# A change to a kernel

A Trainium2 kernel in raw Bass. Each change is traced through the code before it is run; then its result is given, and at the end why.

## The inputs

From the reference program:

~~~python
D_MODEL = 1024
BATCH = 1
SEQ = 256
DEPTH = 2
N_MIXERS = 2
N_HGRN_LAYERS = (DEPTH + 1) // 2
N_DSA_LAYERS = DEPTH // 2
HGRN_EXPAND = 128
HGRN_HEADS = D_MODEL // HGRN_EXPAND
HGRN_DK = HGRN_EXPAND
HGRN_DV = D_MODEL // HGRN_HEADS
HGRN_CHUNK = 32
ATT_HEADS = 16
ATT_HEAD_DIM = D_MODEL // ATT_HEADS
ATT_KV_HEADS = 2
ATT_GROUP = ATT_HEADS // ATT_KV_HEADS
IDX_HEADS = 8
IDX_HEAD_DIM = 64
TOPK_MAX = 256
Q_BLOCK = 128
DSA_SPLITS = (ATT_HEADS * ATT_HEAD_DIM, ATT_KV_HEADS * ATT_HEAD_DIM, ATT_KV_HEADS * ATT_HEAD_DIM,
              IDX_HEADS * IDX_HEAD_DIM, IDX_HEAD_DIM, IDX_HEADS)
DSA_IN_WIDTH = sum(DSA_SPLITS)
REL_BUCKETS = 32
REL_MAX_DIST = 128
D_FF = 2816
CONV_WIDTH = 3
EPS = 1e-6
NEG_BIG = -1e30
TINY = 1e-30
N_EVEN = (DEPTH + 1) // 2
N_ODD = DEPTH // 2
N_NORMS = 6
D_FF_2 = ((8 * D_MODEL // 3 + 127) // 128) * 128
FFN_RES = 0.5
SB_HEADS = 8
SB_HEAD_DIM = 64
SB_WIDTH = SB_HEADS * SB_HEAD_DIM
SB_BLOCK = 128
CONV_CH = D_MODEL // 2
def setup_inputs(seed=0):
    out = dict(first_inputs(seed))
    for name, value in second_inputs(seed + 1).items():
        if name != "x":
            out[name + "_2"] = value
    return out
def setup_inputs(seed=0):
    import zlib
    import numpy as np
    out = dict(_drawn_inputs(seed))
    spreads = {}
    factors = {'gla_b_gate_2': 8.0}
    for name, (base, spread) in spreads.items():
        noise = np.random.default_rng([zlib.crc32(name.encode()), seed]).standard_normal(out[name].shape)
        drawn = base * np.exp(spread * noise) if base else spread * noise
        out[name] = __import__('jax').numpy.asarray(drawn.astype(out[name].dtype))
    for name, factor in factors.items():
        out[name] = (out[name] * factor).astype(out[name].dtype)
    return out
~~~

## The kernel

This version passes the check below. Parts that the changes do not touch are left out, as marked.

~~~python
from contextlib import ExitStack
import math
import numpy as np
import concourse.bass as bass
from concourse import mybir
F32 = mybir.dt.float32
F32R = mybir.dt.float32r
BF16 = mybir.dt.bfloat16
U8 = mybir.dt.uint8
ALU = mybir.AluOpType
ACT = mybir.ActivationFunctionType
AX_X = mybir.AxisListType.X
P = 128
D = 1024
SEQ = 256
NTB = SEQ // P
NK = D // P
FF = 2816
SLAB = 256
# ... lines 20 to 46 left out
EACH = [slice(c, c + 1, 1) for c in range(NK)]
PAIRS = [slice(c, c + 2, 1) for c in range(0, NK, 2)]
# ... lines 49 to 53 left out
WIDE = 2 * SLAB
HALF_K = NK // 2
# ... lines 56 to 58 left out
HGRN_OUT, DSA_OUT, HYB_OUT, GLA_OUT = (2, 3, 0, 1), (0, 1, 2, 3), (0, 1, 2, 3), (1, 2, 3, 0)
# ... lines 60 to 63 left out
def shape_constants():
# ... lines 65 to 80 left out
    for n, m in enumerate(LEVELS):
# ... lines 82 to 84 left out
def group_of(groups, k):
    return next(n for n, g in enumerate(groups) if k in range(NK)[g])
# ... lines 87 to 104 left out
def build(nc, A, out):
    with ExitStack() as ctx:
# ... lines 107 to 113 left out
        h = sb("h", [P, NTB, D])
        x_pair = sb("x_pair", [P, NK, 2, SEQ], F32R)
        x_hi, x_lo = x_pair[:, :, 0, :], x_pair[:, :, 1, :]
        xn = sb("xn", [P, NTB, D])
# ... lines 118 to 124 left out
        ps = ctx.enter_context(nc.psum_tensor("ps", [P, 8, 512], F32))
# ... lines 126 to 205 left out
        xn_ready, turned, x_hi_done, x_ready = sem("xn_ready"), sem("turned"), sem("x_hi_done"), sem("x_ready")
# ... lines 207 to 212 left out
        half_done, y_half = sem("half_done"), sem("y_half")
# ... lines 214 to 241 left out
        def raw_cols(s, a=0, n=SLAB):
            return raw[s][:, :].rearrange("p (c n) -> p c n", c=NK)[:, :, a:a + n]
        def raw_rows(s):
            return raw[s][:, :].rearrange("p (c n) -> p c n", c=2)
        def wide_slab(w, c0, part):
            return w[part * 512:part * 512 + 512, bass.ds(c0, WIDE)].rearrange("(c p) n -> p c n", p=P)
        def raw_wide(s):
            return raw[s][:, :].rearrange("p (c n) -> p c n", c=HALF_K)
# ... lines 250 to 261 left out
        DSA_K, DSA_V, DSA_QI, DSA_KI, DSA_W = 1024, 1152, 1280, 1792, 1856
# ... lines 263 to 298 left out
        first_x = words(4096, NK * SEQ).rearrange("p (k t) -> p k t", t=SEQ)
# ... lines 300 to 303 left out
        def turned_chunks(tb, g, base=4):
            a = tb * 2 + g.start % 2
            return ps[:, base + g.start // 2, :].rearrange("p (c t) -> p c t", t=P)[:, a:a + g.stop - g.start, :]
# ... lines 307 to 312 left out
        def _(sp):
# ... lines 314 to 326 left out
            def load_four_wide(w, c0, n):
                with sp.Fori(0, n) as i:
                    for s in range(RING):
                        sp.wait_ge(slab_ready[s], i + (ring.uses[s] + 1))
                        sp.dma_start(raw_wide(s), wide_slab(w, i * (RING * SLAB) + (c0 + s // 2 * WIDE), s % 2))\
# ... lines 332 to 334 left out
            def load_wide_pair(w, c0, pair):
                for part, s in enumerate(pair):
# ... lines 337 to 382 left out
            for s in range(RING):
                load(s, [(raw_cols(s), col_slab(hgrn_in, D + s * SLAB))])
# ... lines 385 to 392 left out
            load_four_wide(hgrn_in, 2 * D, 2)
# ... lines 394 to 401 left out
            k0, k1 = (dsa_in[:, DSA_K + 64 * j:DSA_K + 64 * j + 64].rearrange("(c p) n -> p c n", p=P) for j in range(2))
            for s, part in DSA_QUERIES[:2]:
                load(s, [(raw_cols(s), col_slab(dsa_in, part * SLAB))])
            load(DSA_KEYS, [(raw_cols(DSA_KEYS, 64 * j, 64), k) for j, k in enumerate([k0, k0, k1, k1])])
            for s, part in DSA_QUERIES[2:]:
                load(s, [(raw_cols(s), col_slab(dsa_in, part * SLAB))])
            load_out(dsa_out, DSA_OUT, DSA_OUT[1:] + DSA_OUT[:1])
# ... lines 409 to 418 left out
            for j, col0 in enumerate(GLA_REST):
                load((3 + j) % RING, [(raw_cols((3 + j) % RING), col_slab(gla_in, col0 * SLAB))])
            for j, pair in enumerate(GLA_PAIRS):
                load_wide_pair(gla_in, 6 * SLAB + j * WIDE, pair)
# ... lines 423 to 429 left out
        def _(pool):
# ... lines 431 to 456 left out
            for s, n in enumerate((3, 2, 2, 2)):
# ... lines 458 to 481 left out
        def _(act):
# ... lines 483 to 511 left out
            def evacuate(s, dst, scale=1.0, func=ACT.Copy, bank=None):
                act.wait_ge(slab_used[s], ring.uses[s] + 1)
                ins = act.activation(dst, ps[:, 4 + s if bank is None else bank, :], func, scale=scale).then_inc(proj_free[s], 1)
                made[s] += 1
                return ins
            def evacuate_pair(pair, dst, func=ACT.Copy, banks=None):
                act.wait_ge(slab_used[pair[1]], ring.uses[pair[1]] + 1)
                for tb, s in enumerate(pair):
                    src = ps[:, 4 + s if banks is None else banks[tb], :].rearrange("p (j c) -> p j c", j=2)
# ... lines 521 to 533 left out
            def square_part(tb, part, times):
                act.wait_ge((h_half, h_ready)[part], times)
                square_half(tb, part, h[:, tb, part * 512:part * 512 + 512], D ** -0.5)
# ... lines 537 to 542 left out
            def square_first(tb):
                act.wait_ge(x_in[tb], 16)
                for part in range(2):
                    square_half(tb, part, h[:, tb, part * 512:part * 512 + 512], D ** -0.5)
                root_of_sum(tb)
            def product_half(tb, last, half, part):
                if part == 0:
                    act.wait_ge(y_half, want(y_half))
# ... lines 551 to 554 left out
                square_half(tb, part, ps[:, 2 * tb + part, :], (2.0 if half else 1.0) * D ** -0.5)
# ... lines 556 to 559 left out
            def split_block(tb, groups, gains, base=4, at={}):
                before = want(turned, NK // 2) - NK // 2
                for g, gain in zip(groups, gains):
# ... lines 563 to 565 left out
                    act.activation(block_chunks(x_hi, tb, g), turned_chunks(tb, g, base), ACT.Copy, scale=gain).then_inc(x_hi_done, 1)
            def split_normed(tb, name, i, at={}):
                split_block(tb, EACH, [col(name, i * NK + c) for c in range(NK)], 4, at)
            def split_first(g):
                act.wait_ge(x_whole, g.stop)
                act.activation(x_hi[:, g, :], first_x[:, g, :], ACT.Copy).then_inc(x_hi_done, 1)
            def ffn(conv, f_conv, f):
# ... lines 573 to 584 left out
                def up_done(b, i):
                    if i is None:
# ... lines 587 to 591 left out
                def start_gate(b, i, odd):
                    up_done(b, i)
                    i = 0 if i is None else i
# ... lines 595 to 627 left out
                def split(b, i, last):
# ... lines 629 to 634 left out
                    dst = x_hi if last else g_hi
# ... lines 636 to 698 left out
            want(turned, NK)
# ... lines 700 to 705 left out
            def linear_attention(H, values, gates, groups, gains):
# ... lines 707 to 716 left out
                for tb in range(NTB):
# ... lines 718 to 721 left out
                    act.activation(head_std[:, tb * H:tb * H + H], head_ssq[:, tb * H:tb * H + H], ACT.Sqrt, scale=H / D,
# ... lines 723 to 744 left out
            def fetch_gain(src):
                act.dma_start(gain_row, src.unsqueeze(0).broadcast_to([P, D])).then_inc(gain_in, 16)
            def normed_ffn(f, norm, updates, conv=False, f_conv=0, after_out=True, last=None, half=False, gain=None, first=True):
                a, b_, c_, _ = FFN_SLOTS[f]
                if last is not None:
                    square_product(0, last, half)
                square_h(0, updates)
                if after_out and first:
# ... lines 753 to 755 left out
                    if last is not None:
# ... lines 757 to 768 left out
                if gain is not None:
# ... lines 770 to 773 left out
            want(y_half, 4 * NTB)
# ... lines 775 to 836 left out
            for l in range(2):
# ... lines 838 to 851 left out
                if l == 0:
# ... lines 853 to 855 left out
                    def attended_high(b):
                        act.wait_ge(sb_pv, 4 * b + 4)
                        act.activation(x_hi[:, 2 * b:2 * b + 2, :], ps[:, VALUE_BANK, :].rearrange("p (c t) -> p c t", t=SEQ), ACT.Copy)\
                            .then_inc(x_hi_done, 1)
# ... lines 860 to 879 left out
                    evacuate_pair((0, 1), hyb["v"], banks=(0, 1))
# ... lines 881 to 906 left out
                    def conv_high(c):
                        act.wait_ge(cv_silu, c + 1)
                        act.activation(x_hi[:, 4 + c, :], hyb["cs"][:, c, :], ACT.Copy).then_inc(x_hi_done, 1)
# ... lines 910 to 919 left out
                else:
# ... lines 921 to 923 left out
                    evacuate_pair((0, 1), la["v"][:, 0:2, :], banks=(0, 1))
# ... lines 925 to 942 left out
                    linear_attention(GLA_HEADS, [(GLA_PAIRS[0], 2)], [(GLA_PAIRS[1], 0), (GLA_PAIRS[2], 2)], EACH,
                                     [col("gla_norm_g_2", c % 2) for c in range(NK)])
# ... lines 945 to 955 left out
        def _(dve):
# ... lines 957 to 965 left out
            def copy_product(s, at, parts=(P, 512), scale=1.0, bank=None):
# ... lines 967 to 969 left out
                dst, src = arena[0:parts[0], at:at + parts[1]], ps[0:parts[0], 4 + s if bank is None else bank, 0:parts[1]]
# ... lines 971 to 990 left out
            def split_block(tb, groups, gains, base=4, at={}):
                for g, gain in zip(groups, gains):
                    if g.start in at:
                        at[g.start]()
                    if g.start % 2 == 0:
                        dve.wait_ge(x_hi_done, want(x_hi_done, 2 // (g.stop - g.start)))
                    dve.scalar_tensor_tensor(block_chunks(x_lo, tb, g), turned_chunks(tb, g, base), gain,
                                             block_chunks(x_hi, tb, g).bitcast(F32), ALU.mult, ALU.subtract).then_inc(x_ready, 1)
            def split_normed(tb, name, i, at={}):
                split_block(tb, EACH, [col(name, i * NK + c) for c in range(NK)], 4, at)
            def whole_first(k):
                dve.wait_ge(turned, NK // 2 + k // 2 + 1)
                dve.tensor_scalar(by_block(first_x[:, k, :]), turned_chunk(k), col("attn_norm", k), None, ALU.mult)\
                    .then_inc(x_whole, 1)
            def split_first(g):
                dve.wait_ge(x_hi_done, want(x_hi_done))
                dve.wait_ge(x_whole, g.stop)
                dve.tensor_tensor(x_lo[:, g, :], first_x[:, g, :], x_hi[:, g, :].bitcast(F32), ALU.subtract).then_inc(x_ready, 1)
# ... lines 1009 to 1020 left out
            def add_half(tb, last, half):
                at = slice(half * 512, half * 512 + 512)
                if half == 0:
                    dve.wait_ge(y_half, want(y_half))
# ... lines 1025 to 1030 left out
            def gain_half(tb, last, eps, half):
                if half == 0:
                    want(y_half)
# ... lines 1034 to 1105 left out
            def after_ffn(f, norm, normed=False, early=None):
# ... lines 1107 to 1115 left out
                else:
# ... lines 1117 to 1124 left out
                    if early is not None:
                        low_one(early)
                    split_normed(1, *norm)
            def ffn(conv, f_conv, f):
# ... lines 1129 to 1142 left out
                def low_of_gated(i, last):
                    for b in range(2):
                        dve.wait_ge(gt_hi[b], i + (q0 + 1))
                        lo, hi = (x_lo, x_hi) if last else (g_lo, g_hi)
# ... lines 1147 to 1159 left out
                def later_taps(i, g, blocks):
# ... lines 1161 to 1166 left out
                    for b in blocks:
                        dve.wait_ge(first_tap[g][b], i + (t0 - 1))
                        tap(b, 1).then_inc(mid_tap[g][b], 1)
                    for b in blocks:
# ... lines 1171 to 1246 left out
            def linear_attention(la, H, dv, groups, gains, value_lows, elsewhere, low_after, last_lows=()):
# ... lines 1248 to 1250 left out
                base = want(la_factors, 0)
# ... lines 1252 to 1269 left out
                def next_level(n, g):
                    m = LEVELS[n]
                    dve.wait_ge(la_factors, base + 2 * n + g + 1)
# ... lines 1273 to 1293 left out
                for g in range(2):
                    dve.wait_ge(la_factors, base + g + 1)
# ... lines 1296 to 1339 left out
            def attended_low(b):
                dve.wait_ge(x_hi_done, want(x_hi_done))
                dve.tensor_tensor(x_lo[:, 2 * b:2 * b + 2, :], ps[:, VALUE_BANK, :].rearrange("p (c t) -> p c t", t=SEQ),
                                  x_hi[:, 2 * b:2 * b + 2, :].bitcast(F32), ALU.subtract)\
                    .then_inc(x_ready, 1)
# ... lines 1345 to 1356 left out
            for k in range(NK):
# ... lines 1358 to 1367 left out
            lb_col = cols[:, row_of["hgrn_lower_bounds"]:row_of["hgrn_lower_bounds"] + NK]
# ... lines 1369 to 1494 left out
            residual_ffn(1, ("ffn_norm", 1), DSA_OUT)
# ... lines 1496 to 1509 left out
            for l in range(2):
                ffn(False, 0, 2 + 2 * l)
                after_ffn(2 + 2 * l, ("norm_g_2", l * 6 + 2), True, 2 if l == 0 else None)
                if l == 0:
# ... lines 1514 to 1516 left out
                    for s, n in enumerate((2, 2, 3)):
# ... lines 1518 to 1531 left out
                    def convolve(n):
                        for _ in range(n):
# ... lines 1534 to 1541 left out
                            if before is not None:
# ... lines 1543 to 1578 left out
                    convolve(40)
                    attended_low(0)
                    bounds(2)
                    bounds(3)
                    convolve(4)
                    softplus(2)
                    softplus(3)
                    convolve(11)
                    attended_low(1)
                    convolve(CONV_CHUNKS * CONV_TAPS)
                    for s in (2, 3):
                        used[s] += 2
                        made[s] += 2
                    dve.wait_ge(cv_tap, CONV_CHUNKS * CONV_TAPS)
                    dve.wait_ge(cv_turn, 1)
                    for tb in range(NTB):
                        ins = dve.bn_stats(ln_stats[:, 6 * tb:6 * tb + 6], ps[:, 6 + tb, :])
                    link(ins)
                    for tb in range(NTB):
                        ins = dve.bn_aggr(ln_mv[:, 2 * tb:2 * tb + 2], ln_stats[:, 6 * tb:6 * tb + 6])
                        if tb == NTB - 1:
                            ins.then_inc(cv_ms, 1)
                    dve.wait_ge(cv_std, 1)
                    link(dve.reciprocal(ln_rstd, ln_std))
                    for tb in range(NTB):
                        dve.tensor_scalar(xn[:, tb, 0:512], ps[:, 6 + tb, :], ln_mv[:, 2 * tb:2 * tb + 1], ln_rstd[:, tb:tb + 1],
                                          ALU.subtract, ALU.mult).then_inc(cv_norm, 1)
                    for c in range(4):
                        dve.wait_ge(x_hi_done, want(x_hi_done))
                        dve.tensor_tensor(x_lo[:, 4 + c, :], hyb["cs"][:, c, :], x_hi[:, 4 + c, :].bitcast(F32), ALU.subtract)\
                            .then_inc(x_ready, 1)
                    low_one(FFN_SLOTS[3][0])
                    low_one(FFN_SLOTS[3][1])
                else:
                    la = gla_views()
                    for s in range(2):
                        used[s] += 1
                        made[s] += 1
                    for s in (2, 3, 0):
                        low_one(s)
                    used[2] += 1
                    dve.wait_ge(slab_used[2], used[2] + 1)
                    dve.tensor_copy(la["rank"], ps[0:GATE_RANK, 2, 0:SEQ]).then_inc(gate_rank, 1)
                    low_one(1)
                    low_one(2)
                    copy_product(3, 0, scale=P ** -0.5)
                    copy_product(0, 512, scale=P ** -0.5)
                    dve.wait_ge(gate_ln, 1)
                    dve.scalar_tensor_tensor(la["x"], la["x"], 0.0, la["e"], ALU.min, ALU.subtract).then_inc(gate_log, 1)
                    low_one(3)
                    copy_product(1, 2 * 512)
                    low_one(0)
                    low_one(1)
                    copy_product(2, 3 * 512)
                    all_copied()
                    dve.wait_ge(gate_decay, 1)
                    for s in (3, 0, 1, 2, 3, 0):
                        used[s] += 1
                        made[s] += 1
                    linear_attention(la, GLA_HEADS, SLAB, EACH, [col("gla_norm_g_2", c % 2) for c in range(NK)], [], [0] * RING,
                                     {1: (2,), 5: (3,), 7: (0,), 9: (1,), 13: (2, 3)}, (0,))
                out_used()
                residual_ffn(3 + 2 * l, ("norm_g_2", l * 6 + 4), (HYB_OUT, GLA_OUT)[l], True, l == 1)
                ffn(False, 0, 3 + 2 * l)
                if l == 0:
                    after_ffn(3, ("norm_g_2", 6), True)
                else:
                    dve.wait_ge(gain_in, want(gain_in, 16))
                    for tb in range(NTB):
                        gain_block(tb, FFN_SLOTS[5][1], 4.0 * EPS)
                        add_normed_block(tb)
        @block.tensor
        def _(pe):
            used, made, want = [0] * RING, [0] * RING, Tally()
            def three(out_ap, a, b, start, stop):
                (a_hi, a_lo), (b_hi, b_lo) = a, b
# ... lines 1655 to 1679 stand in the diff
                return features(s, 4 + s, P, P, SEQ)
            def project_four(how, n, fresh=None):
                with pe.Fori(0, n) as i:
                    for s in range(RING):
                        pe.wait_ge(slab_ready[s], i + (used[s] + 2))
                        pe.wait_ge(proj_free[s], i + (made[s] + 1))
                        (how(s) if s or fresh is None else how(s, fresh)).then_inc(slab_used[s], 1)
                for s in range(RING):
                    used[s] += n
                    made[s] += n
            def begin(s):
                pe.wait_ge(slab_ready[s], used[s] + 2)
                pe.wait_ge(proj_free[s], made[s] + 1)
                used[s] += 1
                made[s] += 1
            def project(how, s):
# ... lines 1696 to 1708 stand in the diff
                if tb == 0:
                    pe.wait_ge(slab_ready[s], used[s] + 2)
                    if part == 0:
                        for q in pair:
                            pe.wait_ge(proj_free[q], made[q] + 1)
                    used[s] += 1
                    made[s] += 1
                ins = tokens_wide(s, 4 + pair[tb] if banks is None else banks[tb], tb, part, fresh, turn_at)
                if tb == NTB - 1:
                    ins.then_inc(slab_used[s], 1)
            def all_copied():
                for s in range(RING):
                    pe.wait_ge(proj_free[s], made[s] + 1)
            def x_new(n=NK):
                return want(x_ready, n) - n
            def x_split(n=NK):
                pe.wait_ge(x_ready, want(x_ready, n))
            def keep_warm(n, bank=7):
                z = zeros.bitcast(BF16)
                for _ in range(n):
                    pe.matmul(ps[:, bank, :], z[:, 0:P], z[:, 0:512], start=True, stop=True, skip_group_check=True)
            def turn_block(tb, base=4):
                for c in range(NK):
                    if c % 4 == 0:
                        pe.wait_ge(xn_ready, want(xn_ready))
                    at = tb * SEQ + c % 2 * P
                    ins = pe.transpose(ps[:, base + c // 2, at:at + P], xn[:, tb, c * P:c * P + P], ident)
                    if c % 2 == 1:
                        ins.then_inc(turned, 1)
            def project_block(slots, need, tb, ks, at={}, begin=0, end=NK - 1):
                for k in ks:
                    s, kk = slots[k // 2], k % 2
                    if (tb, k) in at:
# ... lines 1742 to 1753 stand in the diff
                        ins.then_inc(slab_used[s], 1)
            def project_out(slots, need, at={}, ks=range(NK)):
                for tb in range(NTB):
                    project_block(slots, need, tb, ks, at)
                for s in slots[ks.start // 2:ks.stop // 2]:
                    used[s] += 1
            def turn_after(tb, split):
                pe.wait_ge(x_ready, split)
                turn_block(tb)
            def project_out_turned(slots, groups, warm):
                base = [x_new(len(groups)), x_new(len(groups)), x_new(0)]
                turn_block(0)
                keep_warm(warm, 0)
                project_out(slots, lambda tb, k: base[tb] + group_of(groups, k) + 1,
                            {(0, 4): lambda: turn_after(1, base[1]), (1, 5): lambda: turn_after(0, base[2])})
            def ffn(f, late=False, before_end=lambda: None):
                a, b_, c_, d = FFN_SLOTS[f]
                q0, s0, conv = f * NF, sums_before(f), f < 2
                x0, x1 = x_new(), x_new()
                def turn_tokens(tb):
                    pe.wait_ge(tok_copied, 2 * f + tb + 1)
                    for b in range(2):
                        for g in range(2):
                            c = g * SLAB + b * P
                            ins = pe.transpose(ps[:, 4 + b, g * SEQ + tb * P:g * SEQ + tb * P + P], ff_tok[:, tb, c:c + P], ident)
                        if tb == NTB - 1:
                            ins.then_inc(tok_turned, 1)
                def up_one(after_first):
                    pe.wait_ge(slab_ready[c_], used[c_] + 2)
                    for b in range(2):
                        ins = features(c_, 6 + b, b * P, P, 0)
                        if b == 0:
                            after_first()
                    ins.then_inc(slab_used[c_], 1)
                    pe.wait_ge(slab_ready[d], used[d] + 2)
                    features(d, 6, 0, P, SEQ).then_inc(up_half, 1)
                    features(d, 7, P, P, SEQ).then_inc(slab_used[d], 1)
                def high_sums(s, bank, a):
                    for k in range(NK):
                        at = k * SLAB + a
                        pe.matmul(ps[:, bank, :], w_hi[s][:, at:at + P], x_pair[:, k, :, :].rearrange("p x t -> p (x t)"),
                                  start=k == 0, stop=False, skip_group_check=True)
                def low_sums(s, bank, a):
                    for k in range(NK):
                        at = k * SLAB + a
                        ins = pe.matmul(ps[:, bank, 0:SEQ], w_lo[s][:, at:at + P], x_hi[:, k, :], start=False, stop=k == NK - 1,
                                        skip_group_check=True)
                    return ins
                def up_in_place():
                    pe.wait_ge(slab_ready[c_], used[c_] + NF)
                    for b in range(2):
                        pe.wait_ge(part_sum[0][b], s0 + NF - 2)
                        ins = features(c_, 4 + b, b * P, P, 0)
                    ins.then_inc(slab_used[c_], 1)
                    pe.wait_ge(slab_ready[d], used[d] + NF)
                    features(d, 4, 0, P, SEQ).then_inc(up_half, 1)
                    features(d, 5, P, P, SEQ).then_inc(slab_used[d], 1)
                def up_sums(i, second=False):
                    for g, s in enumerate((c_, d)):
                        pe.wait_ge(slab_ready[s], i + (used[s] + 1))
                        for b in range(2):
                            if second:
                                pe.wait_ge(gt_done[b], q0 + 2 + g)
                            else:
                                pe.wait_ge(part_sum[g][b], i + (s0 - 1))
                            high_sums(s, 4 + 2 * g + b, b * P)
                        for b in range(2):
                            ins = low_sums(s, 4 + 2 * g + b, b * P)
                            ins.then_inc(((gate_half, slab_used[c_]), (up_half, slab_used[d]))[g][b], 1)
                def down_part(s, tb, b, half, last, first=False):
                    hi, lo = (x_hi, x_lo) if last else (g_hi, g_lo)
                    g = (hi[:, b, tb * P:tb * P + P], lo[:, b, tb * P:tb * P + P])
                    return three(ps[:, 2 * tb + half, :], g, weights(s, b * D + half * 512, 512), first and b == 0,
                                 last and b == 1)
                def down(i, first=False):
                    pe.wait_ge(slab_ready[a], i + (used[a] + 3))
# ... lines 1830 to 1835 left out
                turn_at = NK - 1 if late else NK - 2
                pe.wait_ge(slab_ready[a], used[a] + 2)
                tokens_wide(a, 0, 0, 0, x0, turn_at)
                pe.wait_ge(slab_ready[b_], used[b_] + 2)
                tokens_wide(b_, 0, 0, 1, x0, turn_at).then_inc(tok_done, 1)
# ... lines 1841 to 1861 left out
                for tb in range(NTB):
# ... lines 1863 to 1872 left out
                    ins.then_inc(y_half, 1)
                    if tb == NTB - 1:
                        before_end()
# ... lines 1876 to 1882 left out
            def linear_attention(la, H, dv, rest, first, later=None):
# ... lines 1884 to 1887 left out
                def full_scores(n, bank, k, q):
                    ins = pe.matmul(ps[:, bank + n // 4, n % 4 * P:n % 4 * P + P], k, q, start=True, stop=True, skip_group_check=True)
# ... lines 1890 to 1897 left out
                for n in range(2 * H):
                    if later is not None and n == H:
# ... lines 1900 to 1903 left out
                for n, m in enumerate(LEVELS):
                    for g in range(2):
                        between()
                        pe.wait_ge(la_masked, masked + H // 2 + max(2 * (n - 2) + g + 1, 0))
                        if n == 0:
                            pe.wait_ge(la_products, products + g + 1)
                            pe.matmul(ps[:, g, 0:H * 64], const[:, ONES:ONES + P], la["near"][:, g * H * 64:g * H * 64 + H * 64],
                                      start=True, stop=True, skip_group_check=True).then_inc(la_scores, 1)
                            continue
                        pe.wait_ge(la_factors, factors + 2 * n + g + 1)
                        for i in range(H):
# ... lines 1915 to 1917 left out
                            for b in range(P // span):
                                a, c = at + b * span, i * 64 + b * queries
                                q_up = halves(la["qt"][:, a:a + span], m)[1]
                                ins = pe.matmul(ps[b * span:b * span + keys, 2 * (n % 2) + g, c:c + queries]
                                                .rearrange("p (n m) -> p n m", m=m),
                                                la["k"][:, a:a + keys], q_up, start=True, stop=True, skip_group_check=True)
                        ins.then_inc(la_scores, 1)
                def outputs(tb, within):
                    for hd in range(H):
# ... lines 1927 to 1929 left out
                        if within:
                            ins = pe.matmul(o, la["scores"][:, n * P:n * P + P], v_of(la, tb, hd, dv),
                                            start=c % 512 == 0, stop=tb == 0,
                                            skip_group_check=True)
                        else:
                            ins = pe.matmul(o, la["cross"][:, hd * P:hd * P + P], v_of(la, 0, hd, dv), start=False, stop=True,
                                            skip_group_check=True)
# ... lines 1937 to 1961 left out
            turn_block(0)
            turn_block(1)
# ... lines 1964 to 1966 left out
            for b in range(2):
                for k in range(NK):
                    pe.wait_ge(x_whole, k + 1)
                    at = k * SLAB + b * P
                    ins = pe.matmul(ps[:, FIRST_BANK, b * SEQ:b * SEQ + SEQ], raw[0][:, at:at + P], first_x[:, k, :],
                                    start=k == 0, stop=k == NK - 1, skip_group_check=True)
# ... lines 1973 to 1987 left out
            ffn(0, False, lambda: turn_block(0))
            x0, x1 = x_new(), x_new()
            begin(0)
            tokens(0, 0, 0, IDX_HEADS + P, 0, [0], x0)
            turn_block(1)
            tokens(0, 0, 0, IDX_HEADS + P, 0, [1], x1).then_inc(slab_used[0], 1)
            begin(1)
# ... lines 1995 to 1998 left out
            def index_dots(pair):
# ... lines 2000 to 2004 left out
                for i in range(per):
                    for odd in range(2):
                        hd = (max(pair - 1, 0) * per + i) * 2 + odd
                        ins = pe.matmul(ps[:, 2 * pair % 4 + odd, i * S:i * S + S],
                                        dsa["qi"][odd * 64:odd * 64 + 64, hd // 2, tb * P:tb * P + P],
                                        dsa["ki"][odd * 64:odd * 64 + 64, 0:S], start=True, stop=True, skip_group_check=True)
                        if i == per - 1:
                            ins.then_inc(ix_dots, 1)
            copied = list(made)
            begin(0)
            features(0, 4, 0, P, 0)
            for s in range(RING):
                pe.wait_ge(proj_free[s], copied[s] + 1)
            index_dots(0)
            index_dots(1)
            features(0, 4, P, P, SEQ).then_inc(slab_used[0], 1)
            index_dots(2)
            for s in (1, 2, 3):
                project(feature_slab, s)
            for s in (0, DSA_KEYS):
                pe.wait_ge(proj_free[s], made[s] + 1)
            pe.wait_ge(ix_relu, 6)
            UNITS = NTB * ATT_HEADS
            PAIRS_IN_BLOCK = ATT_HEADS // 2
            def queries_keys(pair):
                tb, c = divmod(pair, PAIRS_IN_BLOCK)
                S = (tb + 1) * P
                if pair >= 2:
                    pe.wait_ge(at_max, 2 * (pair - 1))
                for j in range(2):
                    rows_of = slice(64 * j, 64 * j + 64)
                    ins = pe.matmul(ps[:, AT_BANKS[pair % 2][j], 0:S], dsa["q"][rows_of, c, tb * P:tb * P + P],
                                    dsa["k"][rows_of, c // (PAIRS_IN_BLOCK // 2), j, 0:S], start=True, stop=True,
                                    skip_group_check=True)
                ins.then_inc(at_qk, 1)
            def turn_probs(pair):
                tb = pair // PAIRS_IN_BLOCK
                if pair >= 2:
                    pe.wait_ge(at_pt, pair - 1)
                for j in range(2):
                    pe.wait_ge(at_exp, 2 * pair + j + 1)
                    for sb_ in range(tb + 1):
                        at = (j * (tb + 1) + sb_) * P
                        ins = pe.transpose(ps[:, TURNED_BANK + pair % 2, at:at + P], dsa["a"][:, pair % 3, j, sb_ * P:sb_ * P + P], ident)
                ins.then_inc(at_tr, 1)
            def values(pair):
                tb, c = divmod(pair, PAIRS_IN_BLOCK)
                if pair == 0:
                    pe.wait_ge(proj_free[0], made[0] + 1)
                pe.wait_ge(at_pt, pair + 1)
                kv = c // (PAIRS_IN_BLOCK // 2) * 64
                if pair == PAIRS_IN_BLOCK:
                    pe.wait_ge(xn_ready, turned_blocks + 2)
                for j in range(2):
                    hd = 2 * c + j
                    o = ps[:, 4 + hd // 8, hd % 8 * 64:hd % 8 * 64 + 64]
                    for sb_ in range(tb + 1):
                        at = (j * (tb + 1) + sb_) * P
                        ins = pe.matmul(o, dsa["pt"][:, pair % 2, at:at + P], dsa["v"][:, sb_, kv:kv + 64],
                                        start=sb_ == 0, stop=sb_ == tb, skip_group_check=True)
                ins.then_inc(at_pv, 1)
            turned_blocks = want(xn_ready, 0)
            queries_keys(0)
            queries_keys(1)
            project(feature_slab, 0)
            for s in range(1, RING):
                pe.wait_ge(proj_free[s], made[s] + 1)
            for pair in range(UNITS // 2 + 3):
                if 0 < pair < UNITS // 2 - 1:
                    queries_keys(pair + 1)
                if 1 <= pair < UNITS // 2 + 1:
                    turn_probs(pair - 1)
                if pair == UNITS // 2:
                    turn_block(0, HEADS_BANK[0])
                if pair >= 3:
                    values(pair - 3)
            base = x_new(2 * len(PAIRS))
            def heads_split(tb, k):
                return base + tb * len(PAIRS) + k // 2 + 1
# ... lines 2084 to 2090 stand in the diff
            ffn(1)
            turn_block(0)
            ffn(2, True)
            for l in range(2):
                turn_block(0)
                if l == 0:
                    hyb = hyb_views()
                    x0, x1 = x_new(), x_new()
                    def slab_into(bank, s, fresh=None):
                        begin(s)
                        features(s, bank, 0, P, 0, fresh)
                        features(s, bank, P, P, SEQ).then_inc(slab_used[s], 1)
                    for part in range(2):
                        token_part((0, 1), part, 0, x0, (0, 1), NK - 1)
                    slab_into(4, 2, x1)
                    slab_into(5, 3)
                    for part in range(2):
                        token_part((0, 1), part, 1, None, (0, 1))
                    slab_into(6, 2)
                    slab_into(4, 3)
                    def stick_logits(pair):
                        queries, keys, banks = [], [], []
                        for hd in (2 * pair, 2 * pair + 1):
                            a = hd % 2 * 64
                            queries.append(hyb["q"][a:a + 64, pair, :])
                            keys.append(hyb["k"][a:a + 64, pair, :])
                            banks.append(ps[:, Z_BANK[hd], :])
                        if pair >= 2:
                            pe.wait_ge(sb_w, 2 * pair - 2)
                        for q, k, bank in zip(queries, keys, banks):
                            pe.matmul(bank[:, 0:SEQ], k[:, 0:P], q, start=True, stop=False, skip_group_check=True)
                        for q, k, bank in zip(queries, keys, banks):
                            pe.matmul(bank[:, SEQ:SEQ + P], k[:, P:SEQ], q[:, P:SEQ], start=False, stop=False, skip_group_check=True)
                        for bank in banks:
                            diagonal = bank.rearrange("p (b t) -> p b t", b=2)[:, :, 0:P]
                            pe.matmul(diagonal, as_bf16(IDENT, P), as_bf16(STRICT, P).unsqueeze(1).broadcast_to([P, 2, P]),
                                      start=False, stop=False, skip_group_check=True).then_inc(sb_z, 1)
                    def stick_rest(hd):
                        pe.wait_ge(sb_sp, hd + 1)
                        bank, sp_ = ps[:, Z_BANK[hd], :], hyb["sp"][:, hd % 4, :]
                        tri, minus = const[:, TRI:TRI + P], const[:, ONES:ONES + P]
                        pe.matmul(bank[:, 0:SEQ], tri, sp_[:, 0:SEQ], start=False, stop=False, skip_group_check=True)
                        pe.matmul(bank[:, P:SEQ], minus, sp_[:, SEQ:3 * P], start=False, stop=False, skip_group_check=True)
                        pe.matmul(bank[:, SEQ:3 * P], tri, sp_[:, SEQ:3 * P], start=False, stop=True, skip_group_check=True)\
                            .then_inc(sb_rest, 1)
                    def stick_values(pair):
                        pe.wait_ge(sb_w, 2 * pair + 2)
                        both = (2 * pair, 2 * pair + 1)
                        def out_of(hd):
                            a = hd % 2 * 64
                            return ps[a:a + 64, VALUE_BANK, pair % 2 * SEQ:pair % 2 * SEQ + SEQ]
                        for hd in both:
                            pe.matmul(out_of(hd), v_of(hyb, 0, hd, 64), hyb["w"][:, hd % 4, 0:SEQ], start=True, stop=False,
                                      skip_group_check=True)
                        for hd in both:
                            pe.matmul(out_of(hd)[:, P:SEQ], v_of(hyb, 1, hd, 64), hyb["w"][:, hd % 4, SEQ:3 * P], start=False,
                                      stop=True, skip_group_check=True).then_inc(sb_pv, 1)
                    def conv_turned():
                        pe.wait_ge(cv_tap, CONV_CHUNKS * CONV_TAPS)
                        for tb in range(NTB):
                            for c in range(4):
                                ins = pe.transpose(ps[:, 6 + tb, c * P:c * P + P], hyb["co"][:, c, tb * P:tb * P + P], ident)
                        ins.then_inc(cv_turn, 1)
                    def heads(step, pair):
                        step(2 * pair)
                        step(2 * pair + 1)
                    queries_keys_copied = made[2] + 1, made[3] + 1
                    slab_into(5, 0)
                    pe.wait_ge(proj_free[2], queries_keys_copied[0])
                    pe.wait_ge(proj_free[3], queries_keys_copied[1])
                    stick_logits(0)
                    stick_logits(1)
                    slab_into(6, 1)
                    heads(stick_rest, 0)
                    slab_into(4, 2)
                    heads(stick_rest, 1)
# ... lines 2167 to 2174 left out
                    base = x_new(6)
                    def attended_out(tb, half):
                        project_block(HYB_OUT, lambda tb, k: base + k // 2 + 1, tb, range(2 * half, 2 * half + 2))
# ... lines 2178 to 2196 left out
                    project_out(HYB_OUT, lambda tb, k: base + k - 1, ks=range(4, NK))
                    turn_after(0, base + 6)
                else:
                    la = gla_views()
                    x0, x1 = x_new(), x_new()
                    for part in range(2):
                        token_part((0, 1), part, 0, x0, (0, 1), NK - 1)
# ... lines 2204 to 2211 left out
                    for c in range(4):
                        ins = pe.matmul(ps[:, 2 + c // 2, c % 2 * SEQ:c % 2 * SEQ + SEQ], w_gate[0:GATE_RANK, c * P:c * P + P],
                                        la["rank"], start=True, stop=True, skip_group_check=True)
# ... lines 2215 to 2222 left out
                if l == 0:
                    turn_block(0)
# ... lines 2225 to 2230 left out
def kernel(**inputs):
# ... lines 2232 to 2240 left out
    out = nc.dram_tensor("out_0", (1, SEQ, D), F32, kind="ExternalOutput").ap()
# ... lines 2242 to 2244 left out
~~~

## The check

Each version is built for the chip and then run in the instruction-level simulator with its race detector on. The run must end, and the outputs must be finite and agree with the reference within bounds. A version can fail by a data race, a semaphore race, a deadlock, NaN or inf, wrong values, a read of memory that it has not written, or a refusal by the build. The simulator fills memory that was never written with NaN and refuses most reads of bytes that still belong to an earlier tile.

## Change 1, to the kernel above

~~~diff
--- before.py
+++ after.py
@@ -1655,25 +1655,43 @@
                 pe.matmul(out_ap, a_hi, b_hi, start=start, stop=False, skip_group_check=True)
                 pe.matmul(out_ap, a_hi, b_lo, start=False, stop=False, skip_group_check=True)
                 return pe.matmul(out_ap, a_lo, b_hi, start=False, stop=stop, skip_group_check=True)
+            def with_high(out_ap, a_hi, b, start):
+                b_hi, b_lo = b
+                pe.matmul(out_ap, a_hi, b_hi, start=start, stop=False, skip_group_check=True)
+                pe.matmul(out_ap, a_hi, b_lo, start=False, stop=False, skip_group_check=True)
+            def with_low(out_ap, a_lo, b_hi, stop):
+                return pe.matmul(out_ap, a_lo, b_hi, start=False, stop=stop, skip_group_check=True)
             def weights(s, a, n):
                 return w_hi[s][:, a:a + n], w_lo[s][:, a:a + n]
             def acts(k, a=0, n=SEQ):
                 return x_hi[:, k, a:a + n], x_lo[:, k, a:a + n]
             def features(s, bank, a, n, at, fresh=None):
-                for k in range(NK):
-                    if fresh is not None:
-                        pe.wait_ge(x_ready, fresh + max(k + 1, 2 * (bank - 4) + 2))
-                    ins = three(ps[0:n, bank, at:at + SEQ], weights(s, k * SLAB + a, n), acts(k), k == 0, k == NK - 1)
+                out_ap = ps[0:n, bank, at:at + SEQ]
+                for k0 in range(0, NK, 2):
+                    if fresh is None:
+                        for k in (k0, k0 + 1):
+                            ins = three(out_ap, weights(s, k * SLAB + a, n), acts(k), k == 0, k == NK - 1)
+                        continue
+                    pe.wait_ge(x_ready, fresh + 2 * (bank - 4) + 2)
+                    for k in (k0, k0 + 1):
+                        pe.wait_ge(x_hi_done, fresh + k + 1)
+                        for j, w in enumerate(weights(s, k * SLAB + a, n)):
+                            pe.matmul(out_ap, w, x_hi[:, k, :], start=k == 0 and j == 0, stop=False, skip_group_check=True)
+                    for k in (k0, k0 + 1):
+                        pe.wait_ge(x_ready, fresh + k + 1)
+                        ins = pe.matmul(out_ap, weights(s, k * SLAB + a, n)[0], x_lo[:, k, :], start=False, stop=k == NK - 1,
+                                        skip_group_check=True)
                 return ins
-            def tokens(s, bank, a, n, at, blocks=range(NTB), fresh=None, before_end=None):
+            def tokens(s, bank, a, n, at, blocks, fresh):
                 for tb in blocks:
-                    for k in range(NK):
-                        if before_end is not None and k == NK - 2:
-                            before_end()
-                        if fresh is not None:
+                    out_ap = ps[:, bank, at + tb * n:at + tb * n + n]
+                    for k0 in range(0, NK, 2):
+                        for k in (k0, k0 + 1):
+                            pe.wait_ge(x_hi_done, fresh + k + 1)
+                            with_high(out_ap, acts(k, tb * P, P)[0], weights(s, k * SLAB + a, n), k == 0)
+                        for k in (k0, k0 + 1):
                             pe.wait_ge(x_ready, fresh + k + 1)
-                        ins = three(ps[:, bank, at + tb * n:at + tb * n + n], acts(k, tb * P, P), weights(s, k * SLAB + a, n),
-                                    k == 0, k == NK - 1)
+                            ins = with_low(out_ap, acts(k, tb * P, P)[1], weights(s, k * SLAB + a, n)[0], k == NK - 1)
                 return ins
             def feature_slab(s, fresh=None):
                 features(s, 4 + s, 0, P, 0, fresh)
@@ -1696,13 +1714,23 @@
                 begin(s)
                 how(s).then_inc(slab_used[s], 1)
             def tokens_wide(s, bank, tb, part, fresh=None, turn_at=None):
-                for kk in range(HALF_K):
-                    k = part * HALF_K + kk
-                    if fresh is not None:
+                out_ap = ps[:, bank, :]
+                if fresh is None:
+                    for kk in range(HALF_K):
+                        k = part * HALF_K + kk
+                        ins = three(out_ap, acts(k, tb * P, P), weights(s, kk * WIDE, WIDE), k == 0, k == NK - 1)
+                    return ins
+                for k0 in range(0, HALF_K, 2):
+                    for kk in (k0, k0 + 1):
+                        k = part * HALF_K + kk
+                        pe.wait_ge(x_hi_done, fresh + k + 1)
+                        if k == turn_at:
+                            turn_block(1)
+                        with_high(out_ap, acts(k, tb * P, P)[0], weights(s, kk * WIDE, WIDE), k == 0)
+                    for kk in (k0, k0 + 1):
+                        k = part * HALF_K + kk
                         pe.wait_ge(x_ready, fresh + k + 1)
-                    if k == turn_at:
-                        turn_block(1)
-                    ins = three(ps[:, bank, :], acts(k, tb * P, P), weights(s, kk * WIDE, WIDE), k == 0, k == NK - 1)
+                        ins = with_low(out_ap, acts(k, tb * P, P)[1], weights(s, kk * WIDE, WIDE)[0], k == NK - 1)
                 return ins
             def token_part(pair, part, tb, fresh=None, banks=None, turn_at=None):
                 s = pair[part]
@@ -1742,12 +1770,21 @@
                         at[tb, k]()
                     if tb == 0 and kk == 0:
                         pe.wait_ge(slab_ready[s], used[s] + 2)
-                    pe.wait_ge(x_ready, need(tb, k))
-                    for half in range(2):
-                        ins = three(ps[:, 2 * tb + half, :], acts(k, tb * P, P), weights(s, kk * D + half * 512, 512),
-                                    k == begin, k == end)
-                        if k == end and half == 0:
-                            ins.then_inc(y_half, 1)
+                    banks = [ps[:, 2 * tb + half, :] for half in range(2)]
+                    parts = [weights(s, kk * D + half * 512, 512) for half in range(2)]
+                    if k == end:
+                        pe.wait_ge(x_ready, need(tb, k))
+                        for half in range(2):
+                            ins = three(banks[half], acts(k, tb * P, P), parts[half], k == begin, True)
+                            if half == 0:
+                                ins.then_inc(y_half, 1)
+                    else:
+                        pe.wait_ge(x_hi_done, need(tb, k))
+                        for half in range(2):
+                            with_high(banks[half], acts(k, tb * P, P)[0], parts[half], k == begin)
+                        pe.wait_ge(x_ready, need(tb, k))
+                        for half in range(2):
+                            ins = with_low(banks[half], acts(k, tb * P, P)[1], parts[half][0], False)
                     if tb == 0 and k == end:
                         ins.then_inc(half_done, 1)
                     if tb == NTB - 1 and kk == 1:
@@ -2084,7 +2121,9 @@
             def turn_second_block():
                 pe.wait_ge(xn_ready, turned_blocks + 4)
                 turn_after(1, base + len(PAIRS))
-            project_block(DSA_OUT, heads_split, 0, (2, 3, 4, 5, 6, 7, 0, 1), {(0, 6): turn_second_block}, 2, 1)
+            def banks_read():
+                pe.wait_ge(x_ready, base + 2)
+            project_block(DSA_OUT, heads_split, 0, (2, 3, 4, 5, 6, 7, 0, 1), {(0, 2): banks_read, (0, 6): turn_second_block}, 2, 1)
             project_block(DSA_OUT, heads_split, 1, range(NK), {(1, 5): lambda: turn_after(0, base + 2 * len(PAIRS))})
             for s in DSA_OUT:
                 used[s] += 1
~~~

### Trace

1. The hunks in order.
 - `with_high`, `with_low`: two new PE helpers that split `three` into its x_hi products and its x_lo product.
 - `features`: chunks go in pairs. With `fresh`, x_hi products follow `x_hi_done` and x_lo products follow `x_ready`. Banks are 4 and up in the printed calls.
 - `tokens`: the same pairing; `blocks` and `fresh` become required and `before_end` goes. Bank 0 in the printed calls.
 - `tokens_wide`: the same pairing; `turn_block(1)` moves behind `x_hi_done` instead of `x_ready`.
 - `project_block`: banks `2 * tb` and `2 * tb + 1`; every k but `end` waits `x_hi_done`, then `x_ready`, with the same count.
 - DSA output: a new hook `banks_read` at `(0, 2)` waits `x_ready` for `base + 2`.

2. Do `x_hi_done` and `x_ready` count the same events, so that a count for one serves the other? ACT increments `x_hi_done` once per group in `split_block`, and once each in `split_first`, `attended_high` and `conv_high`. DVE increments `x_ready` once per group in `split_block`, `split_first`, `attended_low` and the conv loop.
 For EACH, DVE's `want(x_hi_done, 2 // (g.stop - g.start))` adds 2 at chunks 0, 2, 4, 6, making 8 for 8 groups. For PAIRS it adds 1 four times, making 4 for 4. For hybrid it is 2 attended plus 4 conv, against `x_new(6)`. DVE's tally of `x_hi_done` thus rises exactly with its own `x_ready` increments, so the printed producers make the counters match.

3. Could a new PE wait be met by the wrong increment? All printed `x_hi_done` increments are on ACT, whose queue is strict FIFO, and they only rise. The printed `x_hi` writes inside ffn (`dst = x_hi if last else g_hi`) are followed on DVE through `gt_hi`, a different semaphore. A wait for `fresh + k + 1` means chunk k is written.

4. `features` with `fresh`, `slab_into(4, 2, x1)`. The first wait is `x_ready >= x1 + 2`; then `x_hi_done >= x1 + 1`, w_hi and w_lo against chunk 0; `>= x1 + 2`, chunk 1; then `x_ready >= x1 + 1` and `+ 2` for the low products. The middle trip k0=4 waits 5 and 6; the last waits 7 and 8.
 Start is true once, at k=0 and j=0. Stop is true at k=7 in the low product. The product set is unchanged: w_hi·x_hi, w_lo·x_hi, w_hi·x_lo.
 Does PE write a bank that DVE still reads? Chunks 2b and 2b+1 sit in bank 4+b, and `2 * (bank - 4) + 2` keeps the old maximum's bank term. Bank 4 is covered by count 2, bank 7 by count 8. Later slabs come after the last low wait of 8.

5. `tokens`. The call `tokens(0, 0, 0, IDX_HEADS + P, 0, [0], x0)` binds blocks=[0], fresh=x0, and the second binds [1], x1. A hidden caller cannot be checked. Start falls on k=0's first product, stop on k=7's low product.
 Bank 0 was block 0's residual output. x_hi of block 0 follows `turned`, which follows `xn_ready`, which needs that block's sum already read from banks 0 and 1. The earlier write does not overtake the old reader.

6. `tokens_wide` arithmetic. Part 0 runs k=0..3, part 1 k=4..7; `kk * WIDE` selects the same weight columns. The part boundary leaves the bank group open, as before. Only k=0 starts and only k=7 stops. `turn_block` interrupts the group but writes banks 4 to 7, while the group is in bank 0 in the printed `fresh` calls.

7. The moved `turn_block(1)`: does it overtake DVE's read of block 0's turned chunks? Bank 7 holds chunks 6 and 7. PE writes it for c=6 and 7, at columns 256 to 511, while DVE's `split_block(0)` reads columns 0 to 255 of the same bank; PSUM collisions are judged by bank and quadrant, as the Trainium skill's PSUM page states.
 With turn_at=7 the old code had `x_ready >= x0 + 8`. Now `x_ready` has been waited only to `x0 + 6`, and `x_hi_done` to `x0 + 8`. ACT's reads are finished; DVE's reads of chunks 6 and 7 are not ordered by this wait.
 With turn_at=6 the old wait was `x0 + 7`, so DVE's read of chunk 7 was already outside it. There the order must come from `turn_block`'s own `pe.wait_ge(xn_ready, want(xn_ready))` at c=0 and c=4: if block 1's last xn follows DVE's split of block 0, the reads are done. DVE's split of chunk 6 waits for both of ACT's copies, so ACT's chunk 7 would be covered too.

8. Does `xn_ready` give the same order when `late` is true? The writer of xn block 1 and `after_ffn`'s lines 1117 to 1124 are left out. The printed tail shows `split_normed(1, *norm)` last, with the block 0 split apparently before it. Whether block 1's xn comes after the last chunk of block 0, or in an `at` hook inside that split, is not printed. A hook before chunk 7 would make this a bank conflict. This stays the one open risk.

9. `project_block`. For k other than `end`, both banks get their high products after `x_hi_done`, then both low ones after `x_ready` with the same count. At `end`, `three` runs per half with stop true, and `y_half` goes on half 0 only, so its increment still marks a finished bank. `half_done` and `slab_used` use `ins`, the last low product or last `three`; matmuls complete in program order.
 Hybrid calls use ks 0..1, 2..3 and 4..7 with begin=0, end=7: needs are base+1, base+2, then base+3 to base+6. Each call ends having waited `x_ready`, so any later VALUE_BANK write keeps that order.

10. DSA: ks is 2..7, 0, 1, with begin=2 and end=1. The old first wait was `x_ready >= base + 2`, which also freed two of the turned banks starting at `HEADS_BANK[0]`. Hook `(0, 2)` runs before the first matmul and restores it. At k=6 the low product needs `base + 4`, so all of block 0's turned banks are read before tb=1 writes banks 2 and 3. `turn_second_block` still waits `base + 4` of `x_ready` itself.

11. `project_out_turned`: block 0's first writes to banks 0 and 1 come after `turn_block(0)`, and `keep_warm(warm, 0)` already wrote bank 0 there without an `x_ready` wait. `turn_after` keeps its explicit `x_ready` counts, so its bank protection is unaffected.

12. Cycles: in `split_block`, ACT's x_hi copy needs `turned`, never the new matmuls that read it. Each new wait is met no later than the old `x_ready` wait. No deadlock follows.

13. Weighing: counts, flags and most bank guards are preserved. The riskiest access is the transpose into bank 7 in `tokens_wide`; the line that must close it is `turn_block`'s `xn_ready` wait, which turn_at=6 already relied on. A pass is the likelier forecast, with a PSUM bank race the main alternative.

Verdict before the run: it passes the check (chance of passing: 62 in 100).

### Result

The version passed the check. It also gave the right result on a Trainium2 chip.

## Why change 1 passed

A near version failed with a data race:

~~~text
PsumBankConflict: PSUM bank conflict (core 0): PE WRITE(ps) and the earlier DVE READ(ps) both use PSUM bank 4, partitions 0-31, and nothing orders them: the earlier instruction is DVE instruction #983 and engine PE is only synchronized with DVE instructions through #981.
[cut]
~~~

From that version to this one:

~~~diff
--- before.py
+++ after.py
@@ -1673,4 +1673,5 @@
                             ins = three(out_ap, weights(s, k * SLAB + a, n), acts(k), k == 0, k == NK - 1)
                         continue
+                    pe.wait_ge(x_ready, fresh + 2 * (bank - 4) + 2)
                     for k in (k0, k0 + 1):
                         pe.wait_ge(x_hi_done, fresh + k + 1)
~~~

The easiest place to break is the `fresh` path of `features`. In the printed `slab_into(4, 2, x1)` the output is bank 4, where `turned_chunks` puts transposed chunks 0 and 1. The high products need only `x_hi`, but `x_hi_done` says just that ACT has copied the chunk. DVE then reads the same PSUM bank again in `split_block`, to form `x_lo`, and counts that in `x_ready`.

The old code covered this with `max(k + 1, 2 * (bank - 4) + 2)`. The new code keeps the bank term as `pe.wait_ge(x_ready, fresh + 2 * (bank - 4) + 2)` before the first product: count 2 for bank 4, count 8 for bank 7.

The near version differs only by that line. Its message says a PE write and DVE read #983 share bank 4, with PE synchronized with DVE only through #981. That fits a matmul released by `x_hi_done` before DVE's low read. The message names no source line; the call is likely `slab_into(4, 2, x1)` or another `fresh` call on bank 4.

The rule is from the Trainium skill's PSUM page: two engines must not use one bank and quadrant at once, even at different addresses. The message applies it.

The trace in hindsight. The forecast was right. Step 4 decided it: it asks whether PE overtakes DVE's bank read and closes that with the very line the near version lacks. Step 13 ranked the bank 7 transpose in `tokens_wide` above it; the near run shows bank 4 as a proven failure once its wait goes.

Step 8 rested on left-out `after_ffn` lines, and step 5 noted that hidden `tokens` callers could not be checked. The pass shows no such conflict and no failing caller in the checked run. The omitted ordering stays unprinted, and removing `banks_read` was not run.

To carry over. When a matmul is moved ahead from a semaphore for both operand halves to one for the high half, check whether the old wait also kept its output bank free of the other engine's read, and keep that wait separately.
